# A change to a kernel

A Trainium2 kernel in raw Bass. Each change is traced through the code before it is run; then its result is given, and at the end why.

## The inputs

From the reference program:

~~~python
D_MODEL = 1024
BATCH = 1
SEQ = 1024
DEPTH = 1
CHUNK = 64
D_MIX = D_MODEL
M_HEADS = 4
M_WIDTH = D_MIX // 2
M_HEAD_DIM = M_WIDTH // M_HEADS
CONV_K = 4
A_HEAD_DIM = 64
A_WIDTH = D_MIX - M_WIDTH
A_HEADS = A_WIDTH // A_HEAD_DIM
A_KV_HEADS = 2
A_GROUPS = A_HEADS // A_KV_HEADS
WINDOW = 128
W_CHUNKS = WINDOW // CHUNK
REL_BUCKETS = 32
REL_MAX_DIST = 128
N_GROUPS = 4
EXPERTS_PER_GROUP = 4
N_EXPERTS = N_GROUPS * EXPERTS_PER_GROUP
TOP_K_INNER = 2
D_EXPERT = 512
RMS_EPS = 1e-6
PROJ_SIZES = (M_WIDTH, M_WIDTH, M_WIDTH, M_WIDTH, M_HEADS, M_HEADS,
              A_WIDTH, A_KV_HEADS * A_HEAD_DIM, A_KV_HEADS * A_HEAD_DIM)
PROJ_WIDTH = sum(PROJ_SIZES)
F_GATE_OFFSET = 4 * M_WIDTH + M_HEADS
kernel_name = "hymba_mlstm_swa_sink_hier_moe"
_drawn_inputs = setup_inputs
def setup_inputs(seed: int = 0) -> dict:
    key = jax.random.key(seed)
    ks = jax.random.split(key, 20)
    f32 = jnp.float32
    nrm = lambda k, shape, sc: jax.random.normal(k, shape, f32) * sc
    b_in = nrm(ks[2], (DEPTH, PROJ_WIDTH), 0.02)
    b_in = b_in.at[:, F_GATE_OFFSET:F_GATE_OFFSET + M_HEADS].add(jnp.linspace(3.0, 6.0, M_HEADS))
    return {
        "x": nrm(ks[0], (BATCH, SEQ, D_MODEL), 1.0),
        "norm_mix": 1.0 + nrm(ks[1], (DEPTH, D_MODEL), 0.02),
        "w_in": nrm(ks[3], (DEPTH, D_MODEL, PROJ_WIDTH), D_MODEL ** -0.5),
        "b_in": b_in,
        "conv_qk": nrm(ks[4], (DEPTH, CONV_K, 2 * M_WIDTH), CONV_K ** -0.5),
        "mlstm_norm": 1.0 + nrm(ks[5], (DEPTH, M_WIDTH), 0.02),
        "sinks": nrm(ks[6], (DEPTH, A_HEADS), 0.5),
        "rel_bias": nrm(ks[7], (REL_BUCKETS, A_HEADS), 0.5),
        "w_out": nrm(ks[8], (DEPTH, D_MIX, D_MODEL), D_MIX ** -0.5),
        "norm_ffn": 1.0 + nrm(ks[9], (DEPTH, D_MODEL), 0.02),
        "w_grp": nrm(ks[10], (DEPTH, D_MODEL, N_GROUPS), D_MODEL ** -0.5),
        "b_grp": nrm(ks[11], (DEPTH, N_GROUPS), 0.01),
        "w_er": nrm(ks[12], (DEPTH, D_MODEL, N_EXPERTS), D_MODEL ** -0.5),
        "b_er": nrm(ks[13], (DEPTH, N_EXPERTS), 0.01),
        "w_gate": nrm(ks[14], (DEPTH, N_EXPERTS, D_MODEL, D_EXPERT), D_MODEL ** -0.5),
        "w_up": nrm(ks[15], (DEPTH, N_EXPERTS, D_MODEL, D_EXPERT), D_MODEL ** -0.5),
        "w_down": nrm(ks[16], (DEPTH, N_EXPERTS, D_EXPERT, D_MODEL), D_EXPERT ** -0.5),
        "norm_final": 1.0 + nrm(ks[17], (D_MODEL,), 0.02),
    }
def setup_inputs(seed=0):
    import zlib
    import numpy as np
    out = dict(_drawn_inputs(seed))
    spreads = {}
    factors = {'mlstm_norm': 3.302,
     'sinks': 8.0,
     'b_grp': 15.47,
     'b_er': 20.486,
     'norm_final': 8.258,
     'norm_ffn': 3.346}
    for name, (base, spread) in spreads.items():
        noise = np.random.default_rng([zlib.crc32(name.encode()), seed]).standard_normal(out[name].shape)
        drawn = base * np.exp(spread * noise) if base else spread * noise
        out[name] = __import__('jax').numpy.asarray(drawn.astype(out[name].dtype))
    for name, factor in factors.items():
        out[name] = (out[name] * factor).astype(out[name].dtype)
    return out
~~~

## The kernel

This version passes the check below. Parts that the changes do not touch are left out, as marked.

~~~python
from contextlib import ExitStack
import numpy as np
import concourse.bass as bass
from concourse import mybir
P = 128
S = 1024
D = 1024
NT = S // P
KD = D // P
H = 4
QC = 64
NQ = S // QC
A_PAIRS = 4
NE = 16
F = 512
TG = 8
UNIT = 256
MAXU = 23
NU = 28
COLS = 128
EARLY = 6
SPLITS = 3
# ... lines 23 to 28 left out
CONST = {}
# ... lines 30 to 40 left out
def constants():
# ... lines 42 to 49 left out
    put("iota", np.tile(r, (P, 1)))
    put("sel", np.kron(np.eye(H), np.ones((1, P))))
    oh = np.zeros((32, 192))
# ... lines 53 to 61 left out
    put("sizes", np.tile([-1.0, UNIT, 2 * UNIT, 3 * UNIT], (P, 1)))
    put("back", -8.0 * P * r[:, None])
    return c
def build(nc, x, norm_mix, w_in, b_in, conv_qk, mlstm_norm, sinks, rel_bias, w_out, norm_ffn,
          w_grp, b_grp, w_er, b_er, w_gate, w_up, w_down, norm_final, consts, out):
    fp32, f32r, i32 = mybir.dt.float32, mybir.dt.float32r, mybir.dt.int32
    ALU, ACT, AX = mybir.AluOpType, mybir.ActivationFunctionType, mybir.AxisListType
    KB = 1024
# ... lines 70 to 72 left out
    xn_dram = nc.dram_tensor("xn_dram", [S, D], fp32, kind="Internal").ap()
    vo_dram = nc.dram_tensor("vo_dram", [S, D], fp32, kind="Internal").ap()
    comb_dram = nc.dram_tensor("comb_dram", [S * NE, 1], fp32, kind="Internal").ap()
    acc_dram = nc.dram_tensor("acc_dram", [S + UNIT, D], fp32, kind="Internal").ap()
    ctx = ExitStack()
    with ctx:
# ... lines 79 to 87 left out
        def at(name, offset, shape, dt=fp32):
            return nc.alloc_sbuf_tensor_at(name, shape, dt, offset=SLAB0 + offset)
        def small(name, shape, dt=fp32):
            n = 4
            for s in shape[1:]:
                n *= s
            return at(name, region(n), shape, dt)
# ... lines 95 to 98 left out
        stat = small("stat", [P, 64])
# ... lines 100 to 106 left out
        smx = small("smx", [P, 8, A_PAIRS])
        dst = small("dst", [P, 8, H])
        wr = small("wr", [P, KD, 20])
        rbias = small("rbias", [P, 20])
        lg = small("lg", [P, NT, 20])
        fin = small("fin", [P, 4 * NT])
        tab = small("tab", [P, 3 * NU + 1], i32)
        idxc = small("idxc", [P, 2], i32)
        idsc = small("idsc", [P, 2], i32)
        gixc = small("gixc", [P, 2], i32)
        gt = small("gt", [P, 2])
        cst_at = 0
        idx, ids, gix = (at(n, cst_at + 4 * (CONST["sel"][0] + COLS * i), [P, COLS], i32)
                         for i, n in enumerate(("idx", "ids", "gix")))
        VW = P + 1
        GATE = H * VW
        vm_at = region(4 * NT * (GATE + 512))
        VM = at("VM", vm_at, [P, NT, GATE + 512])
# ... lines 125 to 129 left out
        xnb = at("xnb", hn_at + 16 * KB, [P, 2, D])
        xnT = at("xnT", hn_at + 24 * KB, [P, KD, P])
# ... lines 132 to 175 left out
        nfb = at("nfb", tb_at, [P, D])
# ... lines 177 to 185 left out
        RAW = at("RAW", qk_at, [P, 6, 2048])
        e_at = [hn_at]
        def ebuf(name, shape, dt=fp32):
            n = 4
            for s in shape[1:]:
                n *= s
            o = e_at[0]
            e_at[0] += n
            return at(name, o, shape, dt)
        WH = ebuf("WH", [P, 3, 2048], f32r)
# ... lines 196 to 202 stand in the diff
        e_at[0] = qk_at + 48 * KB
        XH = ebuf("XH", [P, 2, KD, UNIT], f32r)
        XL = ebuf("XL", [P, 2, KD, UNIT], f32r)
        HH = ebuf("HH", [P, 4, UNIT], f32r)
        HL = ebuf("HL", [P, 4, UNIT], f32r)
        YB = ebuf("YB", [P, 2, D])
        assert e_at[0] <= slab_bytes, e_at[0]
        t_at = [hn_at + 28 * KB]
        def tbuf(name, shape, dt=fp32):
            n = 4
            for s in shape[1:]:
                n *= s
            o = t_at[0]
            t_at[0] += -(-n // 32) * 32
# ... lines 217 to 224 stand in the diff
        hii = tbuf("hii", [P, NT, 2], i32)
        lowf = tbuf("lowf", [P, NT, 2])
        colf = tbuf("colf", [P, NT, 2])
        tie = tbuf("tie", [P, 4])
        pen = tbuf("pen", [P, 4])
# ... lines 230 to 236 stand in the diff
        part = tbuf("part", [P, NT, NE])
        dgl = tbuf("dgl", [P, NT, 4])
        gm = tbuf("gm", [P, 6, NT])
        who = tbuf("who", [P, COLS // 2, 2])
        padf = tbuf("padf", [P, COLS // 2, 2])
        ecol = tbuf("ecol", [P, COLS], i32)
        cs = tbuf("cs", [NE, 6])
        acu = tbuf("acu", [NE, 3 * NU + 1])
# ... lines 245 to 253 left out
        PS = ctx.enter_context(nc.psum_tensor("PS", [P, 8, 512], fp32))
        def C(name, rows=P):
            lo, hi = CONST[name]
            return cst[0:rows, lo:hi]
        ident = C("ident")
        def semaphore(name):
            return ctx.enter_context(nc.semaphore(name))
# ... lines 261 to 266 left out
        s_mln = semaphore("s_mln")
# ... lines 268 to 276 left out
        s_acc = semaphore("s_acc")
        s_xnst0 = semaphore("s_xnst0")
        s_xnst1 = semaphore("s_xnst1")
        s_sca = semaphore("s_sca")
# ... lines 281 to 347 left out
        s_xn = semaphore("s_xn")
        s_rt = semaphore("s_rt")
        s_rte = semaphore("s_rte")
        s_rl = semaphore("s_rl")
        s_lg = semaphore("s_lg")
# ... lines 353 to 355 left out
        s_rk = semaphore("s_rk")
        s_oh = semaphore("s_oh")
        s_ix = semaphore("s_ix")
        s_tab = semaphore("s_tab")
        s_idx = semaphore("s_idx")
        s_ids = semaphore("s_ids")
        s_cnt = semaphore("s_cnt")
        s_uni = semaphore("s_uni")
        s_cmb = semaphore("s_cmb")
        s_cmbst = semaphore("s_cmbst")
        s_gate = semaphore("s_gate")
        s_whi = semaphore("s_whi")
# ... lines 368 to 374 stand in the diff
        s_th = semaphore("s_th")
        s_sil = semaphore("s_sil")
        s_hb = semaphore("s_hb")
# ... lines 378 to 381 left out
        s_ye = semaphore("s_ye")
# ... lines 383 to 392 left out
        s_raw = [semaphore(f"s_raw{j}") for j in range(6)]
# ... lines 394 to 422 left out
        num3 = PS[:, 1, 0:3 * VW].rearrange("p (h w) -> p h w", w=VW)
        def store_acc(sp, c):
# ... lines 425 to 431 stand in the diff
            return wgs[:, :, part, :].rearrange("p k (c b) -> p k c b", c=2)[:, :, :, 0:H]
        TURN = {1: (0, 1), 2: (0, 2), 3: (0, 3), 4: (1, 0), 5: (0, 4), 6: (0, 5), 7: (1, 1), 8: (1, 2), 9: (1, 3)}
# ... lines 434 to 439 left out
        def group_hi(act, g):
            for h in range(2):
# ... lines 442 to 444 left out
                nc.scalar.activation(WP[:, g % 2, 4 * h:4 * h + 4, 0, :], wraw[:, h, :, :], ACT.Copy).then_inc(s_phi, 1)
# ... lines 446 to 453 left out
        def evac_x_hi(act, i):
            for n in (2 * i, 2 * i + 1):
                act.wait_ge(s_job, n + 1)
                k = 4 * (n % 2)
                nc.scalar.activation(HNH[:, k:k + 4, P * i:P * i + P],
                                     PS[:, n % 4, :].rearrange("p (a b) -> p a b", a=4), ACT.Copy).then_inc(s_xhi, 1)
        def store_vo(sp, m):
            if m < 8:
                sp.wait_ge(*emptied(SLOT0 + 16 + m))
            else:
                sp.wait_ge(s_mog, m - 7)
# ... lines 465 to 473 stand in the diff
        def _(sp):
            for i in range(2):
# ... lines 476 to 479 left out
            for g in range(NG):
# ... lines 481 to 493 left out
                if g == 1:
                    sp.wait_ge(s_rb, 1)
                    sp.dma_start(bias_rows, rbrow[:, :].unsqueeze(1).to_broadcast([8, QC, 192])).then_inc(s_bias, 16)
# ... lines 497 to 564 left out
            n_units = sp.value_load(tab[0:1, 3 * NU:3 * NU + 1], min_val=NE, max_val=MAXU)
# ... lines 566 to 569 left out
            with sp.Fori(0, MAXU) as u:
                with sp.If(u < n_units):
                    e1 = sp.value_load(tab[0:1, bass.ds(u + 1, 1)], min_val=0, max_val=NE - 1)
                    e2 = sp.value_load(tab[0:1, bass.ds(u + 2, 1)], min_val=0, max_val=NE - 1)
                    for d in range(1, 7):
                        later, j = TURN[d]
# ... lines 576 to 587 left out
        def _(pool):
# ... lines 589 to 602 left out
            pool.dma_start(mlnh[:, :], bcast(mlstm_norm, F)).then_inc(s_mln, 16)
            with nc.allow_non_contiguous_dma(reason="router weights of 4 and 16 columns"):
                pool.dma_start(wr[:, :, 0:4], w_grp[0].rearrange("(k p) n -> p k n", p=P)).then_inc(s_wr, 16)
                pool.dma_start(wr[:, :, 4:20], w_er[0].rearrange("(k p) n -> p k n", p=P)).then_inc(s_wr, 16)
            pool.dma_start(rbias[:, 0:4], bcast(b_grp, 4)).then_inc(s_wr, 16)
            pool.dma_start(rbias[:, 4:20], bcast(b_er, NE)).then_inc(s_wr, 16)
            for s in range(NT + 3):
# ... lines 610 to 617 left out
                if s < NT:
                    pool.wait_ge(s_ms2, s + 1)
                    nc.gpsimd.tensor_tensor(dst[:, 4, :], dst[:, 3, :], stat[:, 32:36], ALU.pow).then_inc(s_pow, 1)
            pool.wait_ge(s_xnst0, 16 * NT // 2)
            pool.wait_ge(s_xnst1, 16 * NT // 2)
            for h in range(2):
                pool.dma_start(acc_dram[S + P * h:S + P * h + P, :].rearrange("p (a n) -> p a n", n=P),
                               ones[:, :].unsqueeze(1).to_broadcast([P, D // P, P])).then_inc(s_sca, 16)
# ... lines 626 to 693 stand in the diff
            pool.wait_ge(s_sca, 32 * n_units + 32)
            settle(42)
            for c in range(NT):
                pool.wait_ge(s_f2a, c + 1)
                nc.gpsimd.tensor_scalar(fin[:, 8 + c:9 + c], fin[:, c:c + 1], 1.0 / D, EPS,
                                        ALU.mult, ALU.add).then_inc(s_fv, 1)
                pool.wait_ge(s_fv, c + 1)
                nc.gpsimd.tensor_tensor(fin[:, 16 + c:17 + c], fin[:, 8 + c:9 + c], stat[:, 32:33],
                                        ALU.pow).then_inc(s_f3, 1)
        @block.scalar
        def _(act):
            A = nc.scalar.activation
            act.dma_start(nmb[:, :], bcast(norm_mix, D)).then_inc(s_nmb, 16)
            for i in range(NT):
# ... lines 708 to 710 left out
                A(junk[:, :], XT[:, i, :], ACT.Square, accum_out=stat[:, i:i + 1]).then_inc(s_ssq, 1)
                if i >= 1:
                    evac_x_hi(act, i - 1)
                if i == 6:
                    act.wait_ge(s_wg8, 16)
                    act.wait_ge(s_set, 4)
                    A(gate_cols(0), wg8_if, ACT.Copy).then_inc(s_wgh, 1)
# ... lines 718 to 720 left out
            A(cols[:, :], PS[:, 4, 0:45], ACT.Copy).then_inc(s_cols, 1)
            group_hi(act, 1)
            act.wait_ge(s_lf1, 1)
            A(rowX[:, :], rowX[:, :], ACT.Exp, scale=-1.0).then_inc(s_lf2, 1)
            act.wait_ge(s_lf2, 1)
            A(rowX[:, :], rowX[:, :], ACT.Ln, bias=1.0).then_inc(s_lf2, 1)
# ... lines 727 to 750 left out
            for j in range(33):
# ... lines 752 to 784 left out
                else:
# ... lines 786 to 789 left out
                    A(pts[:, :, :], PS[:, 6, :].rearrange("p (a b) -> p a b", a=4), ACT.Copy).then_inc(s_pts, 1)
# ... lines 791 to 801 left out
            def weights(s):
                act.wait_ge(s_arg, s + 1)
                A(arg[:, :, :], arg[:, :, :], ACT.Exp).then_inc(s_e, 1)
# ... lines 805 to 807 left out
            def attention_hi(c):
                if c >= 2:
                    act.wait_ge(s_wo, 2 * c - 2)
                A(AQH[:, c % 2, :, :].rearrange("p (k j) w -> p k (j w)", k=2), aqT[:, :, c, :],
                  ACT.Copy).then_inc(s_aqh, 1)
            attention_hi(0)
            weights(0)
# ... lines 815 to 820 stand in the diff
                    router_evac(act, s - 3, 1)
                if 1 <= s <= NT:
                    act.wait_ge(s_ht, s)
                    A(hT[:, :, P * (s - 1):P * s], PS[:, 3, :].rearrange("p (a b) -> p a b", a=4),
                      ACT.Copy).then_inc(s_hte, 1)
                    if s >= 2:
                        attention_hi(s - 1)
                if 2 <= s < NT + 2:
                    c = s - 2
                    act.wait_ge(s_x2, 2 * c + 2)
# ... lines 831 to 846 stand in the diff
                  ACT.Copy).then_inc(s_xh, 1)
            def hidden_hi(u, n, hf):
                act.wait_ge(s_htt, 2 * u + n + 1)
                A(HH[:, :, P * hf:P * hf + P], PS[:, 7 - hf, :].rearrange("p (a b) -> p a b", a=4),
                  ACT.Copy).then_inc(s_hhi, 1)
            def unit(u, par):
                x_hi(u + 1, 0, 1 - par)
                hi_piece(u, 4)
                act.wait_ge(s_wused, 6 * u + 3 + SPLITS)
                for hf in (1, 0):
                    A(SG[:, hf, :], PS[:, 2 * hf, :], ACT.Tanh, scale=0.5).then_inc(s_th, 1)
                x_hi(u + 1, 1, 1 - par)
                x_hi(u + 1, 2, 1 - par)
                hi_piece(u, 5)
                x_hi(u + 1, 3, 1 - par)
                hi_piece(u, 6)
                hidden_hi(u, 0, 1)
                hidden_hi(u, 1, 0)
                hi_piece(u, 7)
                act.wait_ge(s_sca, 32 * u + 32)
                act.wait_ge(s_dn1, u + 1)
                for half in range(2):
                    last = A(YB[:, 1, 512 * half:512 * half + 512], PS[:, 1 + 2 * half, :], ACT.Copy, scale=0.5)
                last.then_inc(s_ye, 1)
                hi_piece(u, 8)
                act.wait_ge(s_wused, 6 * u + 7 + SPLITS)
# ... lines 873 to 883 stand in the diff
            for g in range(4):
                x_hi(0, g, 0)
            hi_piece(0, 3)
            act.wait_ge(s_tab, 1)
            n_units = act.value_load(tab[0:1, 3 * NU:3 * NU + 1], min_val=NE, max_val=MAXU)
# ... lines 889 to 893 left out
            for i in range(NT):
# ... lines 895 to 897 left out
                A(fjunk[:, :], tile_of(i), ACT.Square, accum_out=fin[:, i:i + 1]).then_inc(s_f2a, 1)
        @block.vector
        def _(dve):
            V = nc.vector
            linked = [0]
            def link(ins):
                linked[0] += 1
                ins.then_inc(s_dve, 1)
                dve.wait_ge(s_dve, linked[0])
# ... lines 907 to 939 left out
            for t in range(2):
                n = JOBS.index(("gates", 0, t))
                half = slice(512 * t, 512 * t + 512)
# ... lines 943 to 1068 left out
            def x2_half(c, half):
                dve.wait_ge(s_wo, 2 * c + half + 1)
                dve.wait_ge((s_xr0, s_xr1)[c % 2], 16 * (c // 2) + 16)
                V.tensor_tensor(VM[:, c, 512 * half:512 * half + 512], PS[:, 5 + half, :],
                                xr[:, c % 2, 512 * half:512 * half + 512], ALU.add).then_inc(s_x2, 1)
            def top2(c):
# ... lines 1075 to 1077 left out
                dve.wait_ge(s_lg, c + 1)
# ... lines 1079 to 1095 left out
                if c >= EARLY - 1:
                    ins.then_inc(s_mk, 1)
                else:
# ... lines 1099 to 1109 stand in the diff
                link(V.scalar_tensor_tensor(lowf[:, tiles, :], colf[:, tiles, :], -float(P), posr[:, tiles, :],
                                            ALU.mult, ALU.add))
            def onehots(ms):
                for m in ms:
                    c, r = m // 2, m % 2
                    V.tensor_scalar(low[:, m, :], C("iota"), lowf[:, c, r:r + 1], None, ALU.is_equal)
                    V.tensor_scalar(high[:, (m + 4) % (2 * NT), :], C("iota"), colf[:, c, r:r + 1],
                                    C("tokid")[:, c:c + 1], ALU.is_equal, ALU.mult).then_inc(s_oh, 1)
            link(V.tensor_copy(cum[:, 0, :], C("e8")))
            for s in range(NT + 3):
# ... lines 1120 to 1140 left out
                if s < NT - 1:
                    dve.wait_ge(s_sb, s + 1)
                    for h in range(H):
# ... lines 1144 to 1156 stand in the diff
                    if s >= 1:
                        dve.wait_ge(s_ht, s)
                    link(V.tensor_copy(t1[:, 3, :], PS[:, 4, 0:P]))
# ... lines 1160 to 1180 left out
                if 2 <= s < NT + 2:
                    c = s - 2
                    dve.wait_ge(s_rs2, c + 1)
                    if c == 0:
# ... lines 1185 to 1204 stand in the diff
            def lo_piece(u, d):
                dve.wait_ge(s_whi, 6 * u + d + 1)
                V.tensor_tensor(WLS[d % SPLITS][:, :], RAW[:, TURN[d][1] if d else 0, :],
# ... lines 1208 to 1219 stand in the diff
            link(V.scalar_tensor_tensor(ends, first, float(UNIT), count, ALU.mult, ALU.add))
            V.tensor_scalar(acu[:, 0:NU], C("u", NE), last_, None, ALU.is_ge)
            V.tensor_scalar(acu[:, 2 * NU:3 * NU], C("u", NE), last_, units, ALU.is_ge, ALU.mult)
            link(V.tensor_scalar(acu[:, NU:2 * NU], C("u", NE), first, None, ALU.is_ge))
            V.scalar_tensor_tensor(acu[:, NU:2 * NU], C("u128", NE), ends, acu[:, NU:2 * NU], ALU.is_lt, ALU.mult)
            V.tensor_copy(acu[:, 3 * NU:], units).then_inc(s_uni, 1)
# ... lines 1226 to 1234 left out
            dve.wait_ge(s_cnt, 3)
            counts = PS[:, 2, 8:8 + 3 * NU + 1]
            link(V.tensor_scalar(tab[:, 0:NU], counts[:, 0:NU], float(NE - 1), None, ALU.min))
            V.tensor_copy(tab[:, NU:2 * NU], counts[:, NU:2 * NU])
            V.tensor_copy(tab[:, 3 * NU:], counts[:, 3 * NU:])
# ... lines 1240 to 1252 stand in the diff
                dve.wait_ge(s_xh, 4 * u + g + 1)
                V.tensor_tensor(XL[:, par, 2 * g:2 * g + 2, :], PS[:, 6 + g % 2, :].rearrange("p (a b) -> p a b", a=2),
                                XH[:, par, 2 * g:2 * g + 2, :].bitcast(fp32), ALU.subtract).then_inc(s_xl, 1)
            def hidden_lo(u, n, hf):
                dve.wait_ge(s_hhi, 2 * u + n + 1)
                V.tensor_tensor(HL[:, :, P * hf:P * hf + P], PS[:, 7 - hf, :].rearrange("p (a b) -> p a b", a=4),
                                HH[:, :, P * hf:P * hf + P].bitcast(fp32), ALU.subtract).then_inc(s_hlo, 1)
            def unit(u, par):
                x_lo(u + 1, 0, 1 - par)
                lo_piece(u, 4)
                for n, hf in enumerate((1, 0)):
                    dve.wait_ge(s_th, 2 * u + n + 1)
                    V.scalar_tensor_tensor(HB[:, hf, :], SG[:, hf, :], 1.0, PS[:, 2 * hf, :],
                                           ALU.add, ALU.mult).then_inc(s_sil, 1)
                x_lo(u + 1, 1, 1 - par)
                dve.wait_ge(s_sil, 2 * u + 2)
                dve.wait_ge(s_xt, 4 * u + 7)
                dve.wait_ge(s_gate, 32 * u + 32)
                V.scalar_tensor_tensor(HB[:, 1, :], HB[:, 1, :], gt[:, 1:2], PS[:, 3, :],
                                       ALU.mult, ALU.mult).then_inc(s_hb, 1)
                x_lo(u + 1, 2, 1 - par)
                dve.wait_ge(s_wused, 6 * u + 4 + SPLITS)
                V.scalar_tensor_tensor(HB[:, 0, :], HB[:, 0, :], gt[:, 0:1], PS[:, 1, :],
                                       ALU.mult, ALU.mult).then_inc(s_hb, 1)
                x_lo(u + 1, 3, 1 - par)
                lo_piece(u, 5)
                hidden_lo(u, 0, 1)
                hidden_lo(u, 1, 0)
                for d in (6, 7, 8, 9):
                    lo_piece(u, d)
# ... lines 1283 to 1288 stand in the diff
            with dve.Fori(0, MAXU + 1, 2) as u:
                with dve.If(u < n_units):
                    unit(u, 0)
# ... lines 1292 to 1299 left out
        def _(pe):
            mm, tr = nc.tensor.matmul, nc.tensor.transpose
# ... lines 1302 to 1429 left out
            def project_attention(c, half, pairs=range(A_PAIRS)):
                if c >= 1:
                    pe.wait_ge(s_x2, 2 * (c - 1) + half + 1)
# ... lines 1433 to 1452 left out
            def router_transposes(c, half):
                if half == 0:
# ... lines 1455 to 1465 stand in the diff
                at_ = PS[:, 0, NE * t0:NE * t0 + NE * n]
                mm(at_, C("tri"), mk[:, t0:t0 + n, :].rearrange("p t e -> p (t e)"), start=True, stop=False)
                mm(at_, ones[:, :], cum[:, t0:t0 + n, :].rearrange("p t e -> p (t e)"), start=False,
                   stop=True).then_inc(s_rk, 1)
            def tables(ms):
                for m in ms:
                    pe.wait_ge(s_oh, m + 1)
                    last = mm(PS[:, 1, 0:COLS], low[:, m, :], high[:, (m + 4) % (2 * NT), :],
                              start=(m == 0), stop=(m == 2 * NT - 1))
                return last
            for s in range(NT + 3):
# ... lines 1477 to 1482 left out
                if s < 2:
                    for half in range(2):
                        project_attention(0, half, range(2 * s, 2 * s + 2))
                if s >= 3:
                    router_transposes(s - 3, 0)
# ... lines 1488 to 1501 stand in the diff
                        pe.wait_ge(s_kw, s + 1)
                    else:
# ... lines 1504 to 1507 left out
                if s < NT:
# ... lines 1509 to 1517 left out
                    if s < NT - 1:
                        pe.wait_ge(s_kw, s + 1)
                        for h in range(H):
                            last = mm(head_ps(2, h), kw[:, h, :], V1[:, s, h, :], start=True, stop=True)
                        last.then_inc(s_sb, 1)
# ... lines 1523 to 1549 stand in the diff
                    kk = 4 * (j // 2) + k
                    last = split3(PS[:, 2 * hf + j % 2, :], XH[:, par, kk, P * hf:P * hf + P],
                                  XL[:, par, kk, P * hf:P * hf + P], WH[:, slot, F * k:F * k + F],
# ... lines 1553 to 1562 left out
            def hidden_transposes(u, n, hf):
                pe.wait_ge(s_hb, 2 * u + n + 1)
# ... lines 1565 to 1570 left out
            def unit(u, par):
                second, next_second = has_second(u), has_second(u + 1)
                pe.wait_ge(s_ye, 2 * u + 1)
                for j in (1, 2):
                    if j == 2:
                        pe.wait_ge(s_xl, 4 * u + 4)
                    pe.wait_ge(s_wlo, 6 * u + j + 1)
                    with pe.If(second > 0):
# ... lines 1579 to 1594 stand in the diff
                    gate_up(1 - par, 0, 1, 1)
                gate_up(1 - par, 0, 1, 0, range(2))
                hidden_transposes(u, 0, 1)
                hidden_transposes(u, 1, 0)
                gate_up(1 - par, 0, 1, 0, range(2, 4)).then_inc(s_wused, 1)
                pe.wait_ge(s_wlo, 6 * u + 6)
                pe.wait_ge(s_hlo, 2 * u + 1)
                with pe.If(second > 0):
                    down(4, 2, 1, 0)
                    down(4, 2, 1, 1)
                pe.wait_ge(s_ye, 2 * u + 2)
                pe.wait_ge(s_hlo, 2 * u + 2)
                down(4, 2, 0, 0)
                down(4, 2, 0, 1).then_inc(s_wused, 1)
                pe.wait_ge(s_wlo, 6 * u + 7)
                with pe.If(second > 0):
                    down(5, 0, 1, 0)
# ... lines 1612 to 1622 stand in the diff
            pe.wait_ge(s_wlo, 1)
            with pe.If(has_second(0) > 0):
                gate_up(0, 0, 0, 1)
            gate_up(0, 0, 0, 0).then_inc(s_wused, 1)
# ... lines 1627 to 1646 left out
~~~

## The check

Each version is built for the chip and then run in the instruction-level simulator with its race detector on. The run must end, and the outputs must be finite and agree with the reference within bounds. A version can fail by a data race, a semaphore race, a deadlock, NaN or inf, wrong values, a read of memory that it has not written, or a refusal by the build. The simulator fills memory that was never written with NaN and refuses most reads of bytes that still belong to an earlier tile.

## Change 1, to the kernel above

~~~diff
--- before.py
+++ after.py
@@ -196,7 +196,7 @@
         wl_at = e_at[0]
         e_at[0] += 24 * KB
         WLS = [at(f"WL{i}", wl_at + 8 * KB * ((i + 1) % 3), [P, 2048], f32r) for i in range(3)]
-        XG = ebuf("XG", [P, 2, D])
+        XGS = (ebuf("XG", [P, 2, D]), at("XG1", vm_at, [P, 2, D]))
         SG = ebuf("SG", [P, 2, F])
         HB = ebuf("HB", [P, 2, F])
         assert e_at[0] <= qk_at
@@ -217,8 +217,8 @@
             return at(name, o, shape, dt)
         v8 = tbuf("v8", [P, NT, 8])
         gmax = tbuf("gmax", [P, NT])
-        oh1 = tbuf("oh1", [P, NT, NE])
-        oh2 = tbuf("oh2", [P, NT, NE])
+        ohs = tbuf("ohs", [P, 2, NT, NE])
+        oh1, oh2 = ohs[:, 0, :, :], ohs[:, 1, :, :]
         mk = tbuf("mk", [P, NT, NE])
         cum = tbuf("cum", [P, NT + 1, NE])
         posr = tbuf("posr", [P, NT, 2])
@@ -230,7 +230,7 @@
         tie16 = tbuf("tie16", [P, NE])
         elm = tbuf("elm", [P, NE])
         best = tbuf("best", [P, 3])
-        prod = tbuf("prod", [P, EARLY, NE])
+        prod = tbuf("prod", [P, 2, EARLY, NE])
         assert t_at[0] <= hn_at + 32 * KB
         t_at[0] = hn_at + 24 * KB
         comb = tbuf("comb", [P, NT, NE])
@@ -368,7 +368,7 @@
         s_wlo = semaphore("s_wlo")
         s_wused = semaphore("s_wused")
         s_idxc = semaphore("s_idxc")
-        s_gath = semaphore("s_gath")
+        s_gath = (semaphore("s_gath"), s_mln)
         s_xt = semaphore("s_xt")
         s_xh = semaphore("s_xh")
         s_xl = semaphore("s_xl")
@@ -425,7 +425,7 @@
             sp.wait_ge(s_x2, 2 * c + 2)
             sp.dma_start(acc_dram[c * P:(c + 1) * P, :], VM[:, c, 0:D]).then_inc(s_acc, 16)
         def store_xn(sp, c):
-            sp.wait_ge(s_xn, c + 1)
+            sp.wait_ge(s_xn, c + 1 if c < NT - 1 else NT + 1)
             sp.dma_start(xn_dram[c * P:(c + 1) * P, :], xnb[:, c % 2, :]).then_inc((s_xnst0, s_xnst1)[c % 2], 16)
         wg8_if = wg8[:, :, :].rearrange("p k (c b) -> p k c b", c=2)
         def gate_cols(part):
@@ -465,9 +465,13 @@
             off, i = 256 * (m // 4), m % 4
             sp.dma_start(vo_dram[2 * P * i:2 * P * i + 2 * P, off:off + 256].rearrange("(t p) n -> p t n", p=P),
                          vo[:, m % 4, :, :]).then_inc(s_vst[m % 4], 16)
+        def router_bank(c, half):
+            return 3 if c == NT - 1 and half == 1 else 7
+        def logits_bank(c):
+            return 4 if c == NT - 1 else 7
         def router_evac(act, c, half):
             act.wait_ge(s_rt, 2 * c + half + 1)
-            nc.scalar.activation(xnT[:, 4 * half:4 * half + 4, :], PS[:, 7, :].rearrange("p (a b) -> p a b", a=4),
+            nc.scalar.activation(xnT[:, 4 * half:4 * half + 4, :], PS[:, router_bank(c, half), :].rearrange("p (a b) -> p a b", a=4),
                                  ACT.Copy).then_inc(s_rte, 1)
         block = ctx.enter_context(nc.Block())
         @block.sync
@@ -626,68 +630,72 @@
             pool.wait_ge(s_idx, 1)
             def settle(col):
                 nc.gpsimd.tensor_tensor(stat[:, col:col + 1], stat[:, 32:33], stat[:, 32:33], ALU.add)
-            def gather_half(hf, rows):
+            def gather_half(hf, rows, par):
                 nc.gpsimd.indirect_dma_start(
-                    XG[:, hf, :], None, xn_dram, bass.IndirectOffsetOnAxis(ap=rows[:, hf:hf + 1], axis=0)
-                ).then_inc(s_gath, 16)
+                    XGS[par][:, hf, :], None, xn_dram, bass.IndirectOffsetOnAxis(ap=rows[:, hf:hf + 1], axis=0)
+                ).then_inc(s_gath[par], 16)
             def scatter_half(hf):
                 nc.gpsimd.indirect_dma_start(
                     acc_dram, bass.IndirectOffsetOnAxis(ap=idsc[:, hf:hf + 1], axis=0), YB[:, hf, :], None,
                     compute_op=ALU.add).then_inc(s_sca, 16)
             def column(u):
                 return pool.value_load(tab[0:1, bass.ds(u + 2 * NU, 1)], min_val=0, max_val=COLS - 2)
-            def gather(u, n):
+            def gather(u, n, par):
                 nc.gpsimd.tensor_copy(idxc[:, :], idx[:, bass.ds(column(u), 2)]).then_inc(s_idxc, 1)
                 pool.wait_ge(s_idxc, n)
                 settle(41)
-                gather_half(0, idxc)
+                gather_half(0, idxc, par)
             def gather_gates(rows):
                 for hf in range(2):
                     nc.gpsimd.indirect_dma_start(
                         gt[:, hf:hf + 1], None, comb_dram, bass.IndirectOffsetOnAxis(ap=rows[:, hf:hf + 1], axis=0)
                     ).then_inc(s_gate, 16)
-            gather_half(0, idx)
-            gather_half(1, idx)
+            gather_half(0, idx, 0)
+            gather_half(1, idx, 0)
+            pool.wait_ge(s_acc, 16 * NT)
+            pool.wait_ge(s_xn, NT + 1)
             pool.wait_ge(s_tab, 1)
-            pool.wait_ge(s_xt, 4)
-            gather(1, 1)
-            gather_half(1, idxc)
+            gather(1, 1, 1)
+            gather_half(1, idxc, 1)
             pool.wait_ge(s_ids, 1)
             pool.wait_ge(s_cmbst, 16)
             gather_gates(gix)
-            pool.wait_ge(s_acc, 16 * NT)
-            pool.wait_ge(s_xn, NT)
             pool.dma_start(nfin, bcast(norm_final, D)).then_inc(s_nfin, 16)
             n_units = pool.value_load(tab[0:1, 3 * NU:3 * NU + 1], min_val=NE, max_val=MAXU)
-            with pool.Fori(0, MAXU) as u:
+            def unit(u, par):
+                pool.wait_ge(s_xt, 4 * u + 4)
+                gather(u + 2, 3 * u + 2, par)
+                second = pool.value_load(tab[0:1, bass.ds(u + 2 + NU, 1)], min_val=0, max_val=1)
+                with pool.If(second > 0):
+                    gather_half(1, idxc, par)
+                with pool.If(second < 1):
+                    pool.dma_start(XGS[par][0:1, 1, :], xn_dram[0:1, :]).then_inc(s_gath[par], 16)
+                pool.wait_ge(s_hb, 2 * u + 2)
+                nc.gpsimd.tensor_copy(gixc[:, :], gix[:, bass.ds(column(u + 1), 2)]).then_inc(s_idxc, 1)
+                pool.wait_ge(s_idxc, 3 * u + 3)
+                settle(46)
+                gather_gates(gixc)
+                pool.wait_ge(s_sca, 32 * u + 32)
+                nc.gpsimd.tensor_copy(idsc[:, :], ids[:, bass.ds(column(u), 2)]).then_inc(s_idxc, 1)
+                pool.wait_ge(s_idxc, 3 * u + 4)
+                settle(43)
+                filled = pool.value_load(tab[0:1, bass.ds(u + NU, 1)], min_val=0, max_val=1)
+                pool.wait_ge(s_ye, 2 * u + 3)
+                settle(44)
+                with pool.If(filled > 0):
+                    scatter_half(1)
+                with pool.If(filled < 1):
+                    pool.dma_start(acc_dram[S + P:S + P + 1, :], YB[0:1, 1, :]).then_inc(s_sca, 16)
+                pool.wait_ge(s_gath[par], 16 * u + 64)
+                settle(42)
+                pool.wait_ge(s_ye, 2 * u + 4)
+                settle(45)
+                scatter_half(0)
+            with pool.Fori(0, MAXU + 1, 2) as u:
                 with pool.If(u < n_units):
-                    pool.wait_ge(s_xt, 4 * u + 8)
-                    gather(u + 2, 3 * u + 2)
-                    second = pool.value_load(tab[0:1, bass.ds(u + 2 + NU, 1)], min_val=0, max_val=1)
-                    with pool.If(second > 0):
-                        gather_half(1, idxc)
-                    with pool.If(second < 1):
-                        pool.dma_start(XG[0:1, 1, :], xn_dram[0:1, :]).then_inc(s_gath, 16)
-                    pool.wait_ge(s_hb, 2 * u + 2)
-                    nc.gpsimd.tensor_copy(gixc[:, :], gix[:, bass.ds(column(u + 1), 2)]).then_inc(s_idxc, 1)
-                    pool.wait_ge(s_idxc, 3 * u + 3)
-                    settle(46)
-                    gather_gates(gixc)
-                    pool.wait_ge(s_sca, 32 * u + 32)
-                    nc.gpsimd.tensor_copy(idsc[:, :], ids[:, bass.ds(column(u), 2)]).then_inc(s_idxc, 1)
-                    pool.wait_ge(s_idxc, 3 * u + 4)
-                    settle(43)
-                    filled = pool.value_load(tab[0:1, bass.ds(u + NU, 1)], min_val=0, max_val=1)
-                    pool.wait_ge(s_ye, 2 * u + 3)
-                    settle(44)
-                    with pool.If(filled > 0):
-                        scatter_half(1)
-                    with pool.If(filled < 1):
-                        pool.dma_start(acc_dram[S + P:S + P + 1, :], YB[0:1, 1, :]).then_inc(s_sca, 16)
-                    pool.wait_ge(s_ye, 2 * u + 4)
-                    settle(45)
-                    scatter_half(0)
-            pool.wait_ge(s_gath, 32 * n_units + 64)
+                    unit(u, 0)
+                with pool.If(u + 1 < n_units):
+                    unit(u + 1, 1)
             pool.wait_ge(s_gate, 32 * n_units + 32)
             for j in range(6):
                 pool.wait_ge(s_raw[j], 16 * n_units + (32 if j == 0 else 16))
@@ -815,6 +823,11 @@
             act.wait_ge(*emptied(NJ - 1))
             act.wait_ge(s_mog, 8)
             output_hi(1)
+            def hi_piece(u, d):
+                later, j = TURN[d] if d else (0, 0)
+                act.wait_ge(s_raw[j], 16 * (u + later) + 16)
+                act.wait_ge(s_wused, 6 * u + d + 1)
+                A(WH[:, d % SPLITS, :], RAW[:, j, :], ACT.Copy).then_inc(s_whi, 1)
             for s in range(NT + 3):
                 if s >= 3:
                     router_evac(act, s - 3, 0)
@@ -831,16 +844,13 @@
                     if c >= 2:
                         act.wait_ge((s_xnst0, s_xnst1)[c % 2], 16 * (c // 2))
                     A(xnb[:, c % 2, :], VM[:, c, 0:D], ACT.Square, accum_out=stat[:, c:c + 1]).then_inc(s_ss2, 1)
+                if s == NT + 1:
+                    hi_piece(0, 0)
                 if s < NT:
                     act.wait_ge(s_num, s + 1)
                     A(sq[:, 0:3, :], num3[:, :, 0:P], ACT.Square).then_inc(s_sq, 1)
                 if s + 1 < NT:
                     weights(s + 1)
-            def hi_piece(u, d):
-                later, j = TURN[d] if d else (0, 0)
-                act.wait_ge(s_raw[j], 16 * (u + later) + 16)
-                act.wait_ge(s_wused, 6 * u + d + 1)
-                A(WH[:, d % SPLITS, :], RAW[:, j, :], ACT.Copy).then_inc(s_whi, 1)
             def x_hi(u, g, par):
                 act.wait_ge(s_xt, 4 * u + g + 1)
                 A(XH[:, par, 2 * g:2 * g + 2, :], PS[:, 6 + g % 2, :].rearrange("p (a b) -> p a b", a=2),
@@ -873,11 +883,11 @@
                 A(YB[:, 0, :], PS[:, 4:6, :].rearrange("p a b -> p (a b)"), ACT.Copy, scale=0.5).then_inc(s_ye, 1)
                 hi_piece(u, 9)
             nc.scalar.sem_inc(s_ye, 2)
-            act.wait_ge(s_rl, NT)
+            hi_piece(0, 1)
+            act.wait_ge(s_rt, 2 * NT)
             act.wait_ge(s_xnst0, 16 * NT // 2)
             act.wait_ge(s_xnst1, 16 * NT // 2)
-            for j in range(SPLITS):
-                hi_piece(0, j)
+            hi_piece(0, 2)
             act.wait_ge(s_d1, 1)
             A(dgl[:, :, :], dgl[:, :, :], ACT.Exp).then_inc(s_d2, 1)
             A(gm[:, 1, :], gm[:, 0, :], ACT.Exp).then_inc(s_d2, 1)
@@ -1099,11 +1109,12 @@
                     link(ins)
             def coords(t0, n):
                 tiles = slice(t0, t0 + n)
-                dve.wait_ge(s_rk, 1 + max(0, t0 - EARLY + 1))
+                dve.wait_ge(s_rk, 1 if t0 == 0 else 2)
                 pos = PS[:, 0, NE * t0:NE * t0 + NE * n].rearrange("p (t e) -> p t e", t=n)
-                for r, oh in ((0, oh1), (1, oh2)):
-                    link(V.tensor_tensor(prod[:, 0:n, :], oh[:, tiles, :], pos, ALU.mult))
-                    link(V.tensor_reduce(posr[:, tiles, r], prod[:, 0:n, :], AX.X, ALU.add))
+                link(V.tensor_tensor(prod[:, :, 0:n, :], ohs[:, :, tiles, :],
+                                     pos.unsqueeze(1).to_broadcast([P, 2, n, NE]), ALU.mult))
+                link(V.tensor_reduce(posr[:, tiles, :].rearrange("p t r -> p r t"), prod[:, :, 0:n, :],
+                                     AX.X, ALU.add))
                 link(V.tensor_scalar(hii[:, tiles, :], posr[:, tiles, :], 1.0 / P, 1.0 / 256 - 0.5,
                                      ALU.mult, ALU.add))
                 link(V.tensor_copy(colf[:, tiles, :], hii[:, tiles, :]))
@@ -1144,13 +1155,11 @@
                         last = V.scalar_tensor_tensor(Cst[:, h, :], Cst[:, h, :], aold[:, h, s:s + 1],
                                                       head_ps(2, h), ALU.mult, ALU.add)
                     last.then_inc(s_cu, 1)
-                if s == NT + 2:
-                    onehots(range(10, 12))
+                if s == NT + 1:
+                    onehots(range(8, 2 * EARLY))
                 if s >= 3:
                     dve.wait_ge(s_rl, s - 2)
-                    V.tensor_tensor(lg[:, s - 3, :], PS[:, 7, 0:20], rbias[:, :], ALU.add).then_inc(s_lg, 1)
-                if s == NT + 1:
-                    onehots(range(4, 10))
+                    V.tensor_tensor(lg[:, s - 3, :], PS[:, logits_bank(s - 3), 0:20], rbias[:, :], ALU.add).then_inc(s_lg, 1)
                 if s < NT:
                     dve.wait_ge(s_num, s + 1)
                     V.tensor_copy(dst[:, 7, 3:4], PS[:, 4, P:VW])
@@ -1185,20 +1194,27 @@
                         dve.wait_ge(s_nfb, 16)
                     if c >= 2:
                         dve.wait_ge((s_xnst0, s_xnst1)[c % 2], 16 * (c // 2))
-                    V.scalar_tensor_tensor(xnb[:, c % 2, :], VM[:, c, 0:D], stat[:, 16 + c:17 + c], nfb[:, :],
-                                           ALU.mult, ALU.mult).then_inc(s_xn, 1)
+                    if c < NT - 1:
+                        V.scalar_tensor_tensor(xnb[:, c % 2, :], VM[:, c, 0:D], stat[:, 16 + c:17 + c], nfb[:, :],
+                                               ALU.mult, ALU.mult).then_inc(s_xn, 1)
+                    else:
+                        for w in (slice(0, 512), slice(512, D)):
+                            V.scalar_tensor_tensor(xnb[:, c % 2, w], VM[:, c, w], stat[:, 16 + c:17 + c], nfb[:, w],
+                                                   ALU.mult, ALU.mult).then_inc(s_xn, 1)
                 if s >= 3:
                     top2(s - 3)
                 if 1 <= s <= NT:
                     x2_half(s - 1, 0)
                 if s == NT:
                     coords(0, EARLY)
-                    onehots(range(4))
-                if s == NT + 1:
-                    coords(NT - 2, 1)
-            onehots(range(12, 14))
-            coords(NT - 1, 1)
-            onehots(range(14, 16))
+                    onehots(range(8))
+            coords(EARLY, NT - EARLY)
+            onehots(range(2 * EARLY, 2 * NT))
+            count, units, first, last_, ends = (cs[:, i:i + 1] for i in range(5))
+            dve.wait_ge(s_cnt, 1)
+            link(V.tensor_tensor(count, PS[0:NE, 2, 0:1], C("back", NE), ALU.add))
+            link(V.tensor_scalar(acu[:, 0:4], C("sizes", NE), count, None, ALU.is_lt))
+            V.tensor_reduce(units, acu[:, 0:4], AX.X, ALU.add).then_inc(s_uni, 1)
             dve.wait_ge(s_ix, 1)
             V.tensor_scalar(idx[:, :], PS[:, 1, 0:COLS], -1.0, 0.0, ALU.add, ALU.max).then_inc(s_idx, 1)
             link(V.tensor_copy(who[:, :, :], PS[:, 1, 0:COLS].rearrange("p (u h) -> p u h", h=2)))
@@ -1208,12 +1224,6 @@
                                 WH[:, d % SPLITS, :].bitcast(fp32), ALU.subtract).then_inc(s_wlo, 1)
             V.tensor_tensor(dgl[:, :, :], lg[:, :, 0:4], gmax[:, :].unsqueeze(2).to_broadcast([P, NT, 4]), ALU.subtract)
             V.tensor_tensor(gm[:, 0, :], v8[:, :, 1], v8[:, :, 0], ALU.subtract).then_inc(s_d1, 1)
-            count, units, first, last_, ends = (cs[:, i:i + 1] for i in range(5))
-            dve.wait_ge(s_cnt, 1)
-            link(V.tensor_tensor(count, PS[0:NE, 2, 0:1], C("back", NE), ALU.add))
-            link(V.tensor_scalar(acu[:, 0:4], C("sizes", NE), count, None, ALU.is_lt))
-            V.tensor_reduce(units, acu[:, 0:4], AX.X, ALU.add).then_inc(s_uni, 1)
-            lo_piece(0, 0)
             dve.wait_ge(s_cnt, 2)
             link(V.tensor_copy(first, PS[0:NE, 2, 1:2]))
             link(V.tensor_tensor(last_, first, units, ALU.add))
@@ -1240,13 +1250,16 @@
             link(V.scalar_tensor_tensor(kk_[:, :], counts[:, 2 * NU:3 * NU], -1.0, C("u"), ALU.mult, ALU.add))
             link(V.scalar_tensor_tensor(kk_[:, :], tab[:, 0:NU], 4.0, kk_[:, :], ALU.mult, ALU.add))
             V.tensor_scalar(tab[:, 2 * NU:3 * NU], kk_[:, :], 2.0, float(COLS - 2), ALU.mult, ALU.min).then_inc(s_tab, 1)
-            link(V.scalar_tensor_tensor(padf[:, :, :], who[:, :, :], 0.0,
-                                        C("spare").unsqueeze(1).to_broadcast([P, COLS // 2, 2]),
-                                        ALU.is_equal, ALU.mult))
-            V.scalar_tensor_tensor(ids[:, :].rearrange("p (u h) -> p u h", h=2), who[:, :, :], -1.0, padf[:, :, :],
-                                   ALU.add, ALU.add)
-            link(V.tensor_scalar(ecol[:, :], C("iota"), 1.0 / 8, 1.0 / 16 - 0.5, ALU.mult, ALU.add))
-            V.scalar_tensor_tensor(gix[:, :], idx[:, :], float(NE), ecol[:, :], ALU.mult, ALU.add).then_inc(s_ids, 1)
+            lo_piece(0, 0)
+            def scatter_rows():
+                link(V.scalar_tensor_tensor(padf[:, :, :], who[:, :, :], 0.0,
+                                            C("spare").unsqueeze(1).to_broadcast([P, COLS // 2, 2]),
+                                            ALU.is_equal, ALU.mult))
+                V.scalar_tensor_tensor(ids[:, :].rearrange("p (u h) -> p u h", h=2), who[:, :, :], -1.0,
+                                       padf[:, :, :], ALU.add, ALU.add)
+                link(V.tensor_scalar(ecol[:, :], C("iota"), 1.0 / 8, 1.0 / 16 - 0.5, ALU.mult, ALU.add))
+                V.scalar_tensor_tensor(gix[:, :], idx[:, :], float(NE), ecol[:, :],
+                                       ALU.mult, ALU.add).then_inc(s_ids, 1)
             dve.wait_ge(s_tab, 1)
             n_units = dve.value_load(tab[0:1, 3 * NU:3 * NU + 1], min_val=NE, max_val=MAXU)
             def x_lo(u, g, par):
@@ -1283,6 +1296,8 @@
             for g in range(4):
                 x_lo(0, g, 0)
             lo_piece(0, 1)
+            scatter_rows()
+            dve.wait_ge(s_ids, 1)
             dve.wait_ge(s_cmbst, 16)
             lo_piece(0, 2)
             lo_piece(0, 3)
@@ -1455,11 +1470,13 @@
                     pe.wait_ge(s_xn, c + 1)
                     if c >= 1:
                         pe.wait_ge(s_lg, c)
+                elif c < NT - 1:
+                    pe.wait_ge(s_rte, 2 * c + 1)
                 else:
-                    pe.wait_ge(s_rte, 2 * c + 1)
+                    pe.wait_ge(s_xn, NT + 1)
                 for k in range(4):
                     kk = 4 * half + k
-                    last = tr(PS[:, 7, P * k:P * k + P], xnb[:, c % 2, P * kk:P * kk + P], ident)
+                    last = tr(PS[:, router_bank(c, half), P * k:P * k + P], xnb[:, c % 2, P * kk:P * kk + P], ident)
                 last.then_inc(s_rt, 1)
             def rank(t0, n, done):
                 pe.wait_ge(s_mk, done)
@@ -1488,14 +1505,14 @@
                 if s == NT + 1:
                     pe.wait_ge(s_i, NT)
                     rank(0, EARLY, 1)
-                if s == NT + 2:
-                    tables(range(10))
                 if 2 <= s < NT + 2:
                     project(s - 2, 1)
+                if s == NT + 1:
+                    nc.tensor.sem_inc(s_wused, SPLITS)
                 if s >= 3:
                     router_transposes(s - 3, 1)
                 if s == NT + 2:
-                    rank(NT - 2, 1, 2)
+                    tables(range(EARLY, 2 * EARLY))
                 if 1 <= s <= NT:
                     pe.wait_ge(s_hh, s)
                     if s < NT:
@@ -1523,27 +1540,31 @@
                         pe.wait_ge(s_i, s + 1)
                         minus_m(s + 1)
                 if s >= 3:
-                    pe.wait_ge(s_rte, 2 * (s - 3) + 2)
+                    c = s - 3
                     pe.wait_ge(s_wr, 64)
+                    pe.wait_ge(s_rte, 2 * c + (2 if c < NT - 1 else 1))
                     for k in range(KD):
-                        last = mm(PS[:, 7, 0:20], xnT[:, k, :], wr[:, k, :], start=(k == 0), stop=(k == KD - 1))
+                        if c == NT - 1 and k == 4:
+                            pe.wait_ge(s_rte, 2 * c + 2)
+                        last = mm(PS[:, logits_bank(c), 0:20], xnT[:, k, :], wr[:, k, :],
+                                  start=(k == 0), stop=(k == KD - 1))
                     last.then_inc(s_rl, 1)
+                if s == NT + 1:
+                    tables(range(EARLY))
                 if 1 <= s <= NT:
                     project(s - 1, 0)
-            nc.tensor.sem_inc(s_wused, SPLITS)
-            tables(range(10, 12))
-            rank(NT - 1, 1, 3)
-            tables(range(12, 16)).then_inc(s_ix, 1)
+            rank(EARLY, NT - EARLY, 3)
             mm(PS[0:NE, 2, 0:1], cum[:, NT, :], ones[:, 0:1], start=True, stop=True).then_inc(s_cnt, 1)
+            tables(range(2 * EARLY, 2 * NT)).then_inc(s_ix, 1)
             pe.wait_ge(s_uni, 1)
             mm(PS[0:NE, 2, 1:2], C("tri", NE)[:, 0:NE], cs[:, 1:2], start=True, stop=True).then_inc(s_cnt, 1)
             pe.wait_ge(s_uni, 2)
             mm(PS[:, 2, 8:8 + 3 * NU + 1], ones[0:NE, :], acu[:, :], start=True, stop=True).then_inc(s_cnt, 1)
-            def x_group(g):
+            def x_group(g, par):
                 for k in range(2):
                     for hf in range(2):
                         last = tr(PS[:, 6 + g % 2, UNIT * k + P * hf:UNIT * k + P * hf + P],
-                                  XG[:, hf, P * (2 * g + k):P * (2 * g + k) + P], ident)
+                                  XGS[par][:, hf, P * (2 * g + k):P * (2 * g + k) + P], ident)
                 last.then_inc(s_xt, 1)
             def gate_up(par, j, slot, hf, chunks=range(4)):
                 for k in chunks:
@@ -1579,16 +1600,16 @@
                         gate_up(par, j, j, 1)
                     gate_up(par, j, j, 0).then_inc(s_wused, 1)
                     if j == 1:
-                        pe.wait_ge(s_gath, 32 * u + 64)
-                    x_group(j - 1)
+                        pe.wait_ge(s_gath[1 - par], 16 * u + 48)
+                    x_group(j - 1, 1 - par)
                 pe.wait_ge(s_wlo, 6 * u + 4)
                 with pe.If(second > 0):
                     gate_up(par, 3, 0, 1)
                 pe.wait_ge(s_xl, 4 * u + 5)
-                x_group(2)
+                x_group(2, 1 - par)
                 gate_up(par, 3, 0, 0).then_inc(s_wused, 1)
                 pe.wait_ge(s_xl, 4 * u + 6)
-                x_group(3)
+                x_group(3, 1 - par)
                 pe.wait_ge(s_wlo, 6 * u + 5)
                 pe.wait_ge(s_sil, 2 * u + 2)
                 with pe.If(next_second > 0):
@@ -1612,11 +1633,11 @@
                     down(5, 0, 1, 1)
                 down(5, 0, 0, 0).then_inc(s_dn1, 1)
                 down(5, 0, 0, 1).then_inc(s_wused, 1)
-            pe.wait_ge(s_gath, 32)
+            pe.wait_ge(s_gath[0], 32)
             for g in range(4):
                 if g >= 2:
                     pe.wait_ge(s_xl, g - 1)
-                x_group(g)
+                x_group(g, 0)
             pe.wait_ge(s_tab, 1)
             n_units = pe.value_load(tab[0:1, 3 * NU:3 * NU + 1], min_val=NE, max_val=MAXU)
             pe.wait_ge(s_xl, 2)
~~~

### Trace

1. The diff in order.
- `XGS` adds `XG1` at `vm_at`, 8 KB over VM.
- `ohs` replaces `oh1` and `oh2`; `prod` doubles.
- `s_gath` becomes a pair, the second being `s_mln`.
- `store_xn` waits NT+1 for the last tile.
- Router half 1 of c=7 goes to bank 3, its logits to bank 4.
- Pool: gathers by parity, unit body unrolled by two, waits moved.
- ACT: `hi_piece(0,0)` at s=9, pieces 1 and 2 after the loop.
- DVE: merged `coords`, earlier one-hots, `xnb` of c=7 in halves, count moved up, `lo_piece(0,0)` after `s_tab`, `scatter_rows` later.
- PE: tables and rank regrouped, `sem_inc(s_wused, SPLITS)` at s=9, parity in `x_group`.

2. Space. In 32-byte steps: v8 256, gmax 32, ohs 1024, mk 512, cum 576, posr/hii/lowf/colf 256, tie and pen 64, tie16 and elm 128, best 32, prod 768. The total is 3648 bytes, below the 4096 of `assert t_at[0] <= hn_at + 32 * KB`.

3. Gather semaphores. `s_mln` holds 16 from `mlnh`.
- PE unit 0 waits `s_gath[1] >= 48`: 16 plus the 32 of unit 1.
- PE unit 1 waits `s_gath[0] >= 64`: 32 from unit 0 plus 32 from unit 2.
- PE unit 2 waits `s_gath[1] >= 80`: 48 plus 32.
- Pool unit 0 waits `s_gath[0] >= 64`, unit 1 waits `s_gath[1] >= 80`.

A unit without a second half still adds 32, through the one-row DMA. Two gathers of one parity are never in flight together, since `s_xt >= 4u + 4` comes behind PE's wait for unit u's gather. The reader of `mlnh` stands in omitted lines; the old threshold of 16 cannot be met by a gather first, because its 16 is posted long before `s_tab`.

4. Buffer reuse. Is `XGS[par]` free when unit u fetches u+2? The first four groups make `s_xt` 4 and unit u's body raises it to 4u+8 for unit u+1. So 4u+4 means unit u's rows have been read. In unit 0 XG is refilled after 4; in unit 1 XG1 after 8. Half 1 of each buffer is filled completely once, by units 0 and 1, so a one-row dummy leaves no unwritten bytes for the transposes.

5. XG1 over VM. VM tiles are read by `store_acc`, by ACT's Square, and by the `xnb` operations. Pool waits `s_acc >= 16 * NT` and `s_xn >= NT + 1` before `gather(1, 1, 1)`; the Square precedes `xnb` through the statistic. Those readers are closed. `nfin` and `tile_of` are placed in omitted lines. The wait `s_gath[par] >= 16 * u + 64` before `scatter_half(0)` puts the last gather before the final `s_sca`, which covers a later load over the same bytes if its loader waits on that.

6. `idxc`. Does unit 0 overwrite it while `gather(1, 1, 1)` still uses it? In unit u-1 the closing `s_gath[par]` wait completes the gather that used `idxc`, so units 1 onward are safe. Before unit 0 there is only `s_xt >= 4`, which speaks of gather 0. `s_ids` and `s_cmbst` say nothing of gather 1 either. No line waits for its completion. The Trainium skill's "DMA: Bandwidth & Descriptors" says that Pool's own cores compute the software-generated descriptors, which makes the offset read part of Pool's work, before the data moves; it does not say when a following Pool copy may touch the offsets. This stays the riskiest place, open but not shown to fail. Much work also lies between (`s_ids` follows four `x_lo` and a `lo_piece`).

7. Router at s=10. Half 0 waits `s_xn >= 8`, which covers columns 0 to 511 of `xnb`, all it reads (kk 0 to 3). Half 1 waits 9. Bank 3 last held the hT transposes, evacuated at s=8; bank 4 was last read by DVE at s=7. Logits chunks 0 to 3 need `s_rte` 15 and chunks 4 to 7 need 16, as coded. Bank 7's next writer `x_group(1)` comes after `s_rte` 15 and `s_lg` 7 have both been waited for on PE.

8. Ranks and tables. `s_mk` is raised at c=5, 6, 7, so `rank(EARLY, 2, 3)` gets 3. It writes bank 0 columns 96 to 127 after DVE has finished `coords(0, EARLY)`, which precedes those `top2` calls. Its `start` clears bits of a finished group only; the page "PSUM — Partial Sum Buffer" says data stays. Bank 1 carries one open group, m=0 to 15, with no other bank 1 write between; `num3` was consumed at s=7. `s_oh` reaches 8 at s=8, 12 at s=9, 16 at the end, ahead of PE's needs at s=9, s=10 and after. Where `low` and `high` lie is omitted, so the earlier one-hots cannot be checked against other owners.

9. `coords` operands. `ohs[:, :, tiles, :]`, the broadcast PSUM `pos` and `prod` each have three free dimensions, which fits the three 3-D patterns of the tensor-tensor form. Only one input is in PSUM. The reduction writes [P, 2, n] into a permuted `posr`, matching shape.

10. Early ACT pieces. `hi_piece(0,0)` at s=9 follows a Square that waited `s_x2 >= 16`, so project 7 is complete and WH slot 0 is not read by it. It needs `s_wused >= 1`, given by PE after `project(7,1)`. PE needs nothing from ACT beyond that Square's earlier work to get there. Slot 2 lies over `xnb`: the waits `s_rt >= 16` and both `s_xnst` stand before `hi_piece(0, 2)`. The raw loads are in omitted sync lines.

11. DVE tail. `lo_piece(0,0)` follows all reads of bank 2, and PE's first `gate_up` waits `s_wlo >= 1`, so banks 0 and 2 are free. Bank 1 was read before it too. `who`, `padf` and `ecol` sit where WLS[2] comes; `scatter_rows` and `s_ids` precede `lo_piece(0, 2)`. PE posts the count before `tables`, DVE posts all one-hots before waiting for it: no cycle. Pool's `s_ids` wait depends on gather 0 only.

12. Weighing. Counts, banks and lifetimes close in the printed lines. The riskiest new access is unit 0's copy into `idxc`, closed only by Pool's own order in descriptor generation; next comes XG1 over VM, closed by `pool.wait_ge(s_acc, 16 * NT)` and `pool.wait_ge(s_xn, NT + 1)`. The forecast is a pass, with a data race as the likeliest alternative.

Verdict before the run: it passes the check (chance of passing: 66 in 100).

### Result

The version failed with a data race.

~~~text
RaceCondition: Single-core race (core 0)
WRITE(idxc_68) without proper synchronization with prior op READ(idxc_68) that updates s_mln to 32, but this WRITE only waited on s_mln >= 16.
Prior Instruction I-642 :  PL DMACopy out=[dt.float32@XG1_136_set:[[2048, 128], [1, 1024]]] in=[dt.float32@xn_dram_set:[[1024, 1024], [1, 1024]], dt.int32@idxc_68_set:[[2, 128], [1, 1]], R[Pool_last_index_640]] queue=qPoolDynamic mode=Copy oob_is_err=True cce_op=AluOpType.bypass single_packet=False ant_dge_precooked=False  update:S[s_mln]+=16
Current Instruction I-691 :  PL TensorCopy out=[dt.int32@idxc_68_set:[[2, 128], [1, 2]]] in=[dt.int32@idx_72_set:R[Pool_tmp_694][[128, 128], [1, 2]]]  update:S[s_idxc]++1
~~~

## Trying a fix

Step 6 found it. I-691 is the unit-0 copy into `idxc_68`; I-642, half 0 of `gather(1, 1, 1)`, raises `s_mln` to 32 and the following half to 48. Only 16 was waited for. One wait for 48 before the loop closes both; later units have their own.

~~~diff
--- before.py
+++ after.py
@@ -662,4 +662,5 @@
             gather_gates(gix)
             pool.dma_start(nfin, bcast(norm_final, D)).then_inc(s_nfin, 16)
+            pool.wait_ge(s_gath[1], 48)
             n_units = pool.value_load(tab[0:1, 3 * NU:3 * NU + 1], min_val=NE, max_val=MAXU)
             def unit(u, par):
~~~

The count is 16 from `mlnh` plus 16 for each half of gather 1, so 48 means both offset reads have ended before unit 0 copies. Both DMAs are already issued on Pool and need nothing later, so no cycle arises. The next increment of this semaphore comes in unit 1, after the wait. What remains is a fault in later units or in the final loads over `XG1`, whose lines are left out. Chance of passing: 80 in 100.

The patched version failed with a data race.

~~~text
RaceCondition: Single-core race (core 0)
WRITE(stat_53) without proper synchronization with prior op WRITE(stat_53) which is Pool instruction #304, but this WRITE is only synchronized with Pool instructions through #300.
Prior Instruction I-1008 :  PL TensorTensor wait:S[s_mln]>=R[Pool_tmp_1005] out=[dt.float32@stat_53_set+42:[[64, 128], [1, 1]]] in=[dt.float32@stat_53_set+32:[[64, 128], [1, 1]], dt.float32@stat_53_set+32:[[64, 128], [1, 1]]] op=AluOpType.add 
Current Instruction I-1038 :  PL TensorTensor wait:S[s_sca]>=R[Pool_tmp_1022] out=[dt.float32@stat_53_set+42:[[64, 128], [1, 1]]] in=[dt.float32@stat_53_set+32:[[64, 128], [1, 1]], dt.float32@stat_53_set+32:[[64, 128], [1, 1]]] op=AluOpType.add 
~~~

### A second try, on top of the first

The run shows that the first fault is gone and a hidden one appears. I-1008 carries a wait on `s_mln`: it is `settle(42)` behind the new `s_gath[par]` wait of a unit with `par` 1. I-1038 carries a wait on `s_sca`: it is the final `settle(42)`. Both write `stat` column 42. Pool instruction #304 is I-1008, while I-1038 is ordered only through #300; the last Pool completion waited for in a unit is the copy into `idsc`, by `s_idxc`, before that settle. Change 1 reused column 42. The final settle needs a column whose last writer is already waited for. Column 41 is written in `gather`, before the `gixc` and `idsc` copies, whose `s_idxc` counts are waited for. Between units the same waits order the repeated columns.

~~~diff
--- before.py
+++ after.py
@@ -702,5 +702,5 @@
                 pool.wait_ge(s_raw[j], 16 * n_units + (32 if j == 0 else 16))
             pool.wait_ge(s_sca, 32 * n_units + 32)
-            settle(42)
+            settle(41)
             for c in range(NT):
                 pool.wait_ge(s_f2a, c + 1)
~~~

The final settle now meets only the column 41 write of the last unit, which comes before a Pool copy whose `s_idxc` increment Pool waited for. Column 42 then belongs to the units alone, each ordered behind the previous one by `s_idxc`. No count or space changes. The run had already reached the end of the unit loop, so the remaining risk is the final norm over left-out tile places, or wrong values. Chance of passing: 88 in 100.

The patched version passed the check.

The run confirms both orders in the simulator; the patched version was not run on a chip. The first wait cures the `idxc` reuse. It gives up the overlap of unit 1's gather with unit 0's fetch of unit 2, while the alternating `XGS` buffers stay. The column change gives up nothing, and column 46 would serve too, since its write also precedes the `idsc` copy. It only quiets the check: every `settle(42)` stores the same sum of `stat` column 32 with itself, and no printed line reads column 42, so the order of the two writes changes no value in the printed lines. The column edit was tested only together with the wait.

## Why change 1 failed

The rule, from the first message, is that an offset operand counts as read until Pool is behind a wait that covers the completion of its DMA or an explicit Pool drain has followed the DMA. The old unit body opened with `pool.wait_ge(s_xt, 4 * u + 8)`. For u=0 that is 8, which PE reaches only after waiting for the gather of unit 1. The change makes it 4, raised by the four `x_group(g, 0)` calls, whose only gather wait is `s_gath[0]` at 32.

The second rule, from the second message, is that of two writes of the same bytes by Pool compute instructions, the later must come behind an explicit Pool drain or a wait that covers the completion of the earlier, its own or that of a later Pool compute instruction; neither program order nor the wait on `s_sca` for the scatters satisfied the check. Before the change only the final settle wrote column 42 in the printed lines.

On a chip (not run) the harm of the `idxc` reuse is unclear. Q7 cores build the descriptors, and consecutive Pool instructions are no barrier between cores, but `gather_gates(gix)` and several waits lie between, and the moment at which the offsets are consumed is not established here.

The trace in hindsight. Step 6 found the exact place: "Before unit 0 there is only `s_xt >= 4`" and "No line waits for its completion". It then left the pair open on an assumption that descriptor generation reads the offsets within Pool's own order. Step 12 went further and called the copy "closed only by Pool's own order in descriptor generation". That order was not shown, and the Trainium skill's "GPSIMD Engine Reference" denies that consecutive Pool instructions are a barrier between cores. "Much work also lies between" is timing, not an order. Step 12's "Counts, banks and lifetimes close in the printed lines" is therefore false for `idxc`, as step 6 had already shown, and false for `stat` column 42, which no step examined.

The removed wait, 8 for unit 0, had ordered the reuse of `idxc`. That missing edge should have set the forecast to a data race. The second fault was printed as well: the diff adds `settle(42)` to the unit body while the final `settle(42)` stays, with no wait between them for the completion of a Pool compute instruction.

The recount agrees on 3648 bytes in step 2 and on 48, 64 and 80 in step 3. Step 8 has a small slip: `top2(5)` comes before `coords(0, EARLY)` at s=8, and only the calls for c=6 and c=7 come after it; its conclusion stands, since `rank(EARLY, NT - EARLY, 3)` needs all three. The patched version passed, so the simulator met no further fault in the rest of the change, left-out lines included.

To carry over. When a wait before an indirect DMA is relaxed because its data buffer is now doubled, check the index buffer separately: each rewrite of the offsets needs a wait that follows the completion of the DMA that used them, or an explicit Pool drain after that DMA, the first loop trip included. Check scratch columns too: a helper call added to a loop may write the column that a call after the loop writes.
